# A change to a kernel

A Trainium2 kernel in Tile. Each change is traced through the code before it is run; then its result is given, and at the end why.

## The inputs

From the reference program:

~~~python
D_MODEL = 2048
BATCH = 1
SEQ = 128
DEPTH = 1
DEC_BATCH = 1
DEC_SEQ = 512
PAST_LEN = 256
GRID_W = 64
HEAD_DIM = 128
ATTN_WIDTH = D_MODEL // 2
NA_HEADS = ATTN_WIDTH // HEAD_DIM
POOL_WIDTH = D_MODEL - ATTN_WIDTH
POOL_GROUPS = 4
POOL_GROUP_WIDTH = POOL_WIDTH // POOL_GROUPS
POOL_WINDOWS = (2, 4, 8, 16)
MIX_WIDTH = ATTN_WIDTH + POOL_WIDTH
IN_WIDTH = 3 * ATTN_WIDTH + POOL_WIDTH
WIN_R_MAX = 8
WIN_C = 16
STRIP_C = 2 * WIN_C
Q_BLOCK = 128
D_FF = ((8 * D_MODEL + 3 * 256 - 1) // (3 * 256)) * 256
EPS = 1e-6
NEG = -1e30
kernel_name = "hybrid_natten_poolmix_flow_step"
_drawn_inputs = setup_inputs
def setup_inputs(seed: int = 0) -> dict:
    key = jax.random.key(seed)
    ks = jax.random.split(key, 24)
    f32 = jnp.float32
    def nrm(k, shape, scale):
        return jax.random.normal(k, shape, f32) * scale
    def gain(k, shape):
        return 1.0 + 0.05 * jax.random.normal(k, shape, f32)
    return {
        "x_prompt": nrm(ks[0], (BATCH, SEQ, D_MODEL), 1.0),
        "x_sample": nrm(ks[1], (DEC_BATCH, DEC_SEQ, D_MODEL), 1.0),
        "cache_k": nrm(ks[2], (DEC_BATCH, DEPTH, PAST_LEN, NA_HEADS, HEAD_DIM), 1.0),
        "cache_v": nrm(ks[3], (DEC_BATCH, DEPTH, PAST_LEN, NA_HEADS, HEAD_DIM), 1.0),
        "c": nrm(ks[4], (DEC_BATCH, D_MODEL), 1.0),
        "c_ctx": nrm(ks[5], (D_MODEL,), 1.0),
        "w_ada": nrm(ks[6], (DEPTH, D_MODEL, 6 * D_MODEL), 0.5 * D_MODEL ** -0.5),
        "b_ada": nrm(ks[7], (DEPTH, 6 * D_MODEL), 0.02),
        "norm1_g": gain(ks[8], (DEPTH, D_MODEL)),
        "w_in": nrm(ks[9], (DEPTH, D_MODEL, IN_WIDTH), D_MODEL ** -0.5),
        "q_norm_g": gain(ks[10], (DEPTH, HEAD_DIM)),
        "k_norm_g": gain(ks[11], (DEPTH, HEAD_DIM)),
        "rpb": nrm(ks[12], (DEPTH, NA_HEADS, 2 * WIN_R_MAX - 1, 2 * WIN_C - 1), 0.1),
        "w_pool": nrm(ks[13], (DEPTH, POOL_GROUPS, POOL_GROUP_WIDTH, POOL_GROUP_WIDTH), POOL_GROUP_WIDTH ** -0.5),
        "pool_scale": gain(ks[14], (DEPTH, POOL_WIDTH)),
        "out_norm_attn_g": gain(ks[15], (DEPTH, ATTN_WIDTH)),
        "out_norm_pool_g": gain(ks[16], (DEPTH, POOL_WIDTH)),
        "w_out": nrm(ks[17], (DEPTH, MIX_WIDTH, D_MODEL), MIX_WIDTH ** -0.5),
        "norm2_g": gain(ks[18], (DEPTH, D_MODEL)),
        "w_gate": nrm(ks[19], (DEPTH, D_MODEL, D_FF), D_MODEL ** -0.5),
        "w_up": nrm(ks[20], (DEPTH, D_MODEL, D_FF), D_MODEL ** -0.5),
        "w_down": nrm(ks[21], (DEPTH, D_FF, D_MODEL), D_FF ** -0.5),
    }
def setup_inputs(seed=0):
    import zlib
    import numpy as np
    out = dict(_drawn_inputs(seed))
    spreads = {}
    factors = {'q_norm_g': 7.568,
     'rpb': 7.637,
     'pool_scale': 5.6,
     'out_norm_attn_g': 5.533,
     'out_norm_pool_g': 5.673,
     'norm2_g': 4.224}
    for name, (base, spread) in spreads.items():
        noise = np.random.default_rng([zlib.crc32(name.encode()), seed]).standard_normal(out[name].shape)
        drawn = base * np.exp(spread * noise) if base else spread * noise
        out[name] = __import__('jax').numpy.asarray(drawn.astype(out[name].dtype))
    for name, factor in factors.items():
        out[name] = (out[name] * factor).astype(out[name].dtype)
    return out
~~~

## The kernel

This version passes the check below. Parts that the changes do not touch are left out, as marked.

~~~python
from contextlib import ExitStack
import concourse.bass as bass
import concourse.tile as tile
from concourse import mybir
from concourse.masks import make_identity
from concourse._compat import with_exitstack
F32 = mybir.dt.float32
F32R = mybir.dt.float32r
BF16 = mybir.dt.bfloat16
AF = mybir.ActivationFunctionType
ALU = mybir.AluOpType
AX = mybir.AxisListType
PSUM = bass.MemoryType.PSUM
P = 128
D = 2048
NKT = D // P
NT = 5
TOK = NT * P
HB = TOK // 2
SMP = 512
HEADS = 8
DH = 128
AW = 1024
# ... lines 24 to 26 left out
GRID_W = 64
ROWS = 8
WIN_C = 16
# ... lines 30 to 36 stand in the diff
def tile_hybrid_step(
    ctx: ExitStack,
    tc: tile.TileContext,
# ... lines 40 to 59 left out
    y_sample: bass.AP,
    new_k: bass.AP,
    new_v: bass.AP,
# ... lines 63 to 68 stand in the diff
        if t == NT - 1:
            return dram_ap(prompt, c0, [[D, P], [1, cn]])
        return dram_ap(sample, t * 16 * D + c0, [[D, 16], [GRID_W * D, ROWS], [1, cn]])
    const = ctx.enter_context(tc.tile_pool(name="const", bufs=1))
    dram = ctx.enter_context(tc.tile_pool(name="dram", bufs=1, space=bass.MemoryType.DRAM))
# ... lines 74 to 77 left out
    wp_cm = tc.tile_pool(name="wp", bufs=1)
    wp = wp_cm.__enter__()
    def five(tag):
        return t5.tile([P, 512], F32, tag=("ta", "tb")[tag], name=("ta", "tb")[tag], bufs=5)
# ... lines 82 to 88 left out
    ident = const.tile([P, P], F32, name="ident")
    make_identity(nc, ident)
    ones = const.tile([P, P], F32, name="ones")
# ... lines 92 to 101 left out
    gqk = const.tile([P, 2], F32, name="gqk")
    nc.vector.tensor_scalar(gqk[:, 0:1], vec[:, V_QG : V_QG + 1], DH**-0.5, None, op0=ALU.mult)
    nc.vector.tensor_copy(gqk[:, 1:2], vec[:, V_KG : V_KG + 1])
    ssa = const.tile([P, NT, HEADS], F32, name="ssa")
# ... lines 106 to 109 left out
        hi = [hp.tile([P, TOK], F32R, tag=f"hi{k}", name=f"{which}hi{k}") for k in range(NKT)]
        lo = [hp.tile([P, TOK], F32R, tag=f"lo{k}", name=f"{which}lo{k}") for k in range(NKT)]
        return hi, lo
    def split(raw, lo_eng):
        hi = wp.tile([P, 512], F32R, tag="whi", name="whi", bufs=5)
        lo = wp.tile([P, 512], F32R, tag="wlo", name="wlo", bufs=5)
        nc.scalar.copy(hi, raw)
        lo_eng.tensor_tensor(lo, raw, hi.bitcast(F32), op=ALU.subtract)
        return hi, lo
    def load_raw():
        return wp.tile([P, 1024], F32, tag="raw", name="raw", bufs=3)
    def load_k(w, k0, nk, cols, raw=None):
        raw = load_raw() if raw is None else raw
        r3 = raw.rearrange("p (k n) -> p k n", k=nk)
        at = 0
        for c0, cn in cols:
            nc.sync.dma_start(
                r3[:, :, at : at + cn],
                w[k0 * P : (k0 + nk) * P, c0 : c0 + cn].rearrange("(k p) n -> p k n", p=P),
            )
            at += cn
        return raw
    def mm3(out, xhi, xlo, whi, wlo, first, last):
        mm(out, lhsT=xhi, rhs=whi, start=first, stop=False)
        mm(out, lhsT=xhi, rhs=wlo, start=False, stop=False)
        mm(out, lhsT=xlo, rhs=whi, start=False, stop=last)
# ... lines 136 to 141 left out
        lo_eng.tensor_tensor(lo, h, hi.bitcast(F32), op=ALU.subtract)
    def transpose_h(xn, c0, kt, psum, pool, which, hi, lo, lo_eng):
        ps_s = psum.tile([P, 512], F32, tag="tp", name="ps_s")
        ps_p = psum.tile([P, P], F32, tag="tq", name="ps_p")
        for t in range(4):
            nc.tensor.transpose(ps_s[:, t * P : (t + 1) * P], xn[t][:, c0 : c0 + P], ident)
        nc.tensor.transpose(ps_p, xn[4][:, c0 : c0 + P], ident)
        modulate(which, kt, hi, lo, ps_s, ps_p, pool, lo_eng)
    h_hi, h_lo = alloc_h("h")
    with (
        tc.tile_pool(name="start", bufs=1) as sp,
# ... lines 153 to 189 stand in the diff
                bsc = vec[:, V_BADA + sc_vec * NKT + k0 :][:, :n].unsqueeze(2).broadcast_to([P, n, 2])
                gain = vec[:, v_n + k0 :][:, :n].unsqueeze(2).broadcast_to([P, n, 2])
                dst = gs[which][:, k0 : k0 + n, :]
                nc.vector.tensor_tensor(dst, scale, bsc, op=ALU.add)
                nc.vector.scalar_tensor_tensor(dst, dst, 1.0, gain, op0=ALU.add, op1=ALU.mult)
# ... lines 195 to 201 stand in the diff
        for t in range(NT):
            xt = sp.tile([P, D], F32, tag=f"x{t}", name=f"x{t}")
            nc.sync.dma_start(xt, token_ap(x_sample, x_prompt, t, 0, D))
            junk = sp.tile([P, D], BF16, tag="junk", name="junk")
            nc.scalar.activation(junk, xt, AF.Square, accum_out=ss1[:, t : t + 1])
# ... lines 207 to 232 stand in the diff
                nc.scalar.dma_start(v_s[slot][:, vc], vacc[t][vb])
            nc.scalar.dma_start(new_v[:, vc], vacc[4][vb])
            for t, slot, h0 in ((0, 2, 64), (1, 3, 64), (2, 2, 0), (3, 3, 0)):
                nc.scalar.dma_start(v_s[slot, h0 : h0 + 64, vc], vacc[t][vb][h0 : h0 + 64, :])
    def run(gens):
        for g in gens:
            next(g, None)
    def drain(*gens):
        for g in gens:
            for _ in g:
                pass
    def gemm_in(cols, psum, bg):
        n = sum(cn for _, cn in cols)
        ps = [psum.tile([P, 512], F32, tag="g", name="g", bufs=NT)[:, :n] for _ in range(NT)]
        per = 1024 // n
        for k0 in range(0, NKT, per):
            raw = load_k(w_in, k0, per, cols)
            for i in range(2):
                whi, wlo = split(raw[:, i * 512 : i * 512 + 512], nc.gpsimd)
                for j in range(per // 2):
                    kt = k0 + i * per // 2 + j
                    wc = slice(j * n, j * n + n)
                    for t in range(NT):
                        tk = slice(t * P, (t + 1) * P)
                        mm3(ps[t], h_hi[kt][:, tk], h_lo[kt][:, tk], whi[:, wc], wlo[:, wc], kt == 0, kt == NKT - 1)
                    for g, steps in bg:
                        run([g] * steps)
        return ps
    def to_sbuf(ps):
# ... lines 262 to 272 stand in the diff
            for i in range(2):
                for s in range(2):
                    part, cs = raw[:, i * 512 : i * 512 + 512], c4[:, k0 + i, s : s + 1]
                    if k0 + i == 0:
                        nc.vector.tensor_scalar(acc[:, s, :], part, cs, None, op0=ALU.mult)
                    else:
# ... lines 279 to 287 stand in the diff
            for s in range(2):
                tr = psum.tile([P, 512], F32, tag="o", name="tr")
                for q in range(4):
                    nc.tensor.transpose(tr[:, q * P : (q + 1) * P], acc[:, s, q * P : (q + 1) * P], ident)
                nc.vector.tensor_reduce(
                    red[:, :, s], tr.rearrange("p (c k) -> p c k", c=4), axis=AX.X, op=ALU.add
                )
            if kind == 2:
                bg = vec[:, V_BADA + 5 * NKT + 4 * n :][:, :4].unsqueeze(2).broadcast_to([P, 4, 2])
                nc.vector.tensor_tensor(g2c[:, 4 * n : 4 * n + 4, :], red, bg, op=ALU.add)
            elif kind == 1:
                finish_mod(which, 4 * n, 4, red, None, 3, 4)
            else:
                finish_mod(which, 4 * n, 4, None, red, 3, 4)
# ... lines 302 to 312 stand in the diff
        for g in gens:
            yield from g
    def attention(pair, ev, ap, psum):
        kn_out = new_k.rearrange("p (h d) -> p h d", d=DH)
# ... lines 317 to 330 stand in the diff
            if t == 4:
# ... lines 332 to 368 stand in the diff
            nc.sync.dma_start(vt[:, 0:7, :], v_s[:, :, hc].rearrange("c p d -> p c d"))
            nc.sync.dma_start(vt[:, 7:9, :], cache_v[:, hc].rearrange("(c p) d -> p c d", p=P))
            rt = ap.tile([P, RW], F32, tag="rt", name="rt", bufs=1)
            first = RPB_PAD + head * RPB_H + 7 * 31 + 15 - 16 + RW - 1
            nc.sync.dma_start(rt, dram_ap(rpb, rpb.shape[0] - 1 - first, [[1, 16], [31, 8], [1, RW]]))
            bm = ap.tile([P, 4, 256], F32, tag="bm", name="bm", bufs=1)
# ... lines 375 to 381 left out
            ):
                cols = sn // 8
                src = rt[:, RW - 1 - r0 :]
                src = bass.AP(tensor=src.tensor, offset=src.offset, ap=[list(src.ap[0]), [-1, cols], [-31, 8]])
                nc.gpsimd.tensor_tensor(
                    bm[:, cb, s0 : s0 + sn].rearrange("p (c r) -> p c r", r=8),
                    src,
# ... lines 389 to 438 stand in the diff
    at_cm = tc.tile_pool(name="att", bufs=1)
    ap = at_cm.__enter__()
    cmask = ap.tile([P, 4, 256], F32, name="cmask")
    nc.sync.dma_start(cmask, col_mask)
    kgb = ap.tile([P, DH], F32, name="kgb")
    nc.sync.dma_start(kgb, dram_ap(k_norm_g, 0, [[0, P], [1, DH]]))
    ad_cm = tc.tile_pool(name="ada", bufs=1)
    ad = ad_cm.__enter__()
    units = (
        [lambda p, n=n: ada_rows(2, 0, n, psum, p) for n in range(4)]
        + [lambda p, n=n: ada_cols(2, 1, n, psum, p) for n in range(4)]
# ... lines 450 to 463 stand in the diff
    po = po_cm.__enter__()
    z = [po.tile([P, TOK], F32, name=f"z{e}") for e in range(8)]
    sqs = po.tile([P, TOK], F32, name="sqs")
    rsp = const.tile([P, NT], F32, name="rsp")
    rsa = const.tile([P, NT], F32, name="rsa")
    def split_u(ps):
        n = ps[0].shape[-1]
        out = []
# ... lines 472 to 479 stand in the diff
        for gl in range(u[0][0].shape[-1] // 256):
            g = g0 + gl
# ... lines 482 to 493 left out
            for ct in range(2):
# ... lines 495 to 500 left out
                mm(dp, lhsT=u[4][0][:, cs], rhs=bp, start=True, stop=False)
                mm(dp, lhsT=u[4][1][:, cs], rhs=bp, start=False, stop=True)
                d = po.tile([P, TOK], F32, tag="dT", name="dT", bufs=4)
                nc.vector.tensor_tensor(d[:, 0:SMP], ds, rc[:, 0:SMP], op=ALU.mult)
# ... lines 505 to 510 stand in the diff
                yp = psum.tile([P, P], F32, tag="o", name="yp")
                for ct in range(2):
                    w_ = wpl[:, ct, et * P : et * P + P]
                    mm(ys, lhsT=w_, rhs=dT[ct][:, 0:SMP], start=ct == 0, stop=ct == 1)
# ... lines 515 to 517 left out
                scale = vec[:, V_PS + e : V_PS + e + 1]
                nc.scalar.activation(z[e][:, 0:SMP], ys, AF.Copy, scale=scale)
                nc.scalar.activation(z[e][:, SMP:TOK], yp, AF.Copy, scale=scale)
                if e == 0:
                    nc.gpsimd.tensor_tensor(sqs, z[e], z[e], op=ALU.mult)
                else:
                    sq = po.tile([P, TOK], F32, tag="sq", name="sq", bufs=1)
# ... lines 525 to 530 stand in the diff
        m_lo[kt] = hp.tile([P, TOK], F32R, tag=f"lo{kt}", name=f"mlo{kt}")
        return m_hi[kt], m_lo[kt]
    def attn_merge():
        ss = po.tile([P, NT], F32, name="ssm")
        nc.vector.tensor_reduce(ss, ssa, axis=AX.X, op=ALU.add)
        rstd(rsa, ss, NT, AW)
        yield
        for kt in range(8):
            am = po.tile([P, TOK], F32, tag="am", name="am", bufs=2)
            nc.sync.dma_start(am, a_s[kt])
            hi, lo = merged(kt)
# ... lines 542 to 544 left out
    def pool_merge(e0, e1):
        for e in range(e0, e1):
            gain = vec[:, V_OP + e : V_OP + e + 1]
            hi, lo = merged(8 + e)
# ... lines 549 to 551 left out
    def pool_stats():
        ps = psum.tile([P, NT, 2], F32, tag="o", name="pst")
        for t in range(NT):
            mm(ps[:, t, :], lhsT=sqs[:, t * P : (t + 1) * P], rhs=ones[:, 0:2], start=True, stop=True)
        ss = po.tile([P, NT], F32, name="ssp")
# ... lines 557 to 561 left out
    u_ps = gemm_in([(3 * AW + 512, 256)], psum, [(pool0, 1)])
    drain(pool0)
    pool1 = pooling(2, split_u(u_ps))
    u_ps = gemm_in([(3 * AW + 768, 256)], psum, [(pool1, 1)])
    drain(pool1)
    drain(attn_merge())
    pool2 = chain(pooling(3, split_u(u_ps)), pool_merge(6, 8), pool_stats())
    drain(pool_merge(0, 6))
    def gemm_out(n, k_from, bg):
        ps = [psum.tile([P, 512], F32, tag="g", name="g", bufs=NT) for _ in range(NT)]
        for k0 in range(k_from, k_from + 8, 2):
            raw = load_k(w_out, k0, 2, [(n * 512, 512)])
            for i in range(2):
                kt = k0 + i
                whi, wlo = split(raw[:, i * 512 : i * 512 + 512], nc.gpsimd)
                for t in range(NT):
                    tk = slice(t * P, (t + 1) * P)
# ... lines 579 to 587 left out
    ps = gemm_out(1, 0, [(pool2, 1)])
    drain(pool2)
    po_cm.__exit__(None, None, None)
    op_cm = tc.tile_pool(name="outp", bufs=1)
# ... lines 592 to 598 stand in the diff
        bb = pool.tile([P, 512], F32, tag="gbias", name="gbias", bufs=1)
        nc.sync.dma_start(bb, dram_ap(b_ada, v * D + n * 512, [[0, P], [1, 512]]))
        for s in range(2):
# ... lines 602 to 615 stand in the diff
                tiles = [op.tile([P, 512], F32, tag="xo", name="xo", bufs=NT) for _ in range(NT)]
            else:
                tiles = [five(n // 2) for _ in range(NT)]
# ... lines 619 to 627 stand in the diff
            nc.sync.dma_start(x2_s[t][:, n * 512 : n * 512 + 512], x2[n][t])
    drain(ada2)
    rs2 = const.tile([P, NT], F32, name="rs2")
    nc.vector.tensor_reduce(rs2, ss2, axis=AX.X, op=ALU.add)
# ... lines 632 to 638 left out
    fin = ctx.enter_context(tc.tile_pool(name="fin", bufs=1, reuse_waits="tile"))
    hop_cm = tc.tile_pool(name="hop", bufs=1, reuse_waits="tile")
# ... lines 641 to 655 stand in the diff
        f = pool.tile([P, 8, P], F32, tag="wf", name="wf", bufs=wf_bufs)
        nc.sync.dma_start(f[:, 4:8, :].rearrange("p s n -> p (s n)").rearrange("p (k n) -> p k n", k=2), src)
        tt = lambda o, a, b, op: nc.gpsimd.tensor_tensor(f[:, o, :], f[:, a, :], f[:, b, :], op=op)
        tt(0, 7, 5, ALU.add)
# ... lines 660 to 662 left out
        hi = pool.tile([P, 7, P], F32R, tag="xhi", name="xhi", bufs=bufs)
        lo = pool.tile([P, 7, P], F32R, tag="xlo", name="xlo", bufs=bufs)
# ... lines 665 to 670 left out
        for b, (xs, ys) in zip(ps, PRODUCTS):
# ... lines 672 to 674 left out
    def combine(ps, c):
        p1, p6, p5, p7, p3, p4, p2 = ps
        add = lambda o, a, b: nc.vector.tensor_tensor(o, a, b, op=ALU.add)
# ... lines 678 to 686 left out
    h_op = [
        (hop.tile([P, 7, HB], F32R, name=f"hop_hi{k}"), hop.tile([P, 7, HB], F32R, name=f"hop_lo{k}"))
        for k in range(8)
    ]
    def norm2(k, xa, xb, tag, bufs):
        c0 = (k % 4) * P
        f = full_f()
        pr = psum.tile([P, 512], F32, tag=tag, name="n2p", bufs=bufs)
        for j, xn in ((0, xa), (1, xb)):
            kt = k + 8 * j
# ... lines 697 to 708 left out
        for j, xn in ((0, xa), (1, xb)):
            kt = k + 8 * j
            d = f[:, 4 + 2 * j : 6 + 2 * j, :].rearrange("p s n -> p (s n)")
            nc.tensor.transpose(pr[:, j * P : (j + 1) * P], xn[4][:, c0 : c0 + P], ident)
            nc.vector.tensor_scalar(
                d[:, SMP:TOK],
                pr[:, j * P : (j + 1) * P],
                gs[2][:, kt, 1:2],
                sh[2][:, kt, 1:2],
# ... lines 718 to 727 stand in the diff
            src = w.rearrange("(h k p) n -> p k h n", h=2, p=P)[:, k, :, pair * 256 : pair * 256 + 256]
            products(ps, x_operands(src, *where), h_op[k], k == 0, k == 7)
            yield
# ... lines 731 to 734 left out
    for n, tag in ((1, 0), (3, 1)):
        tiles = [five(tag) for _ in range(NT)]
        for t in range(NT):
            nc.sync.dma_start(tiles[t], x2_s[t][:, n * 512 : n * 512 + 512])
# ... lines 739 to 744 stand in the diff
    drain(gate)
    tw_cm.__exit__(None, None, None)
    t5_cm.__exit__(None, None, None)
    gu = ctx.enter_context(tc.tile_pool(name="gu", bufs=1, side="right", reuse_waits="tile"))
    def four():
        return [gu.tile([P, HB], F32, tag="c", name="c", bufs=8) for _ in range(4)]
    for pair in range(NPAIR):
        if pair:
            ps = banks()
            drain(gate_or_up(w_gate, pair, ps, gu, 3, 3))
# ... lines 755 to 758 left out
        ps = banks()
        drain(gate_or_up(w_up, pair, ps, gu, 3, 3))
        c = four()
        combine(ps, c)
        for q in range(4):
            nc.vector.tensor_tensor(c[q], c[q], sg[q], op=ALU.mult)
# ... lines 765 to 776 stand in the diff
            for i in range(2):
                d = acc[j][:, 2 * i : 2 * i + 2, :].rearrange("p s n -> p (s n)")
                kt = 2 * j + i
                for s, sl in ((0, slice(0, SMP)), (1, slice(SMP, TOK))):
                    nc.scalar.activation(d[:, sl], d[:, sl], AF.Copy, scale=g2c[:, kt, s : s + 1])
        for t in range(NT):
            xt = dp.tile([P, 512], F32, tag="xt", name="xt", bufs=4)
            nc.sync.dma_start(xt, x2_s[t][:, j2 * 512 : j2 * 512 + 512])
            tr = psum.tile([P, 512], F32, tag="x", name="ytr", bufs=1)
            for q in range(4):
                j, i = 2 * j2 + q // 2, q % 2
                d = acc[j][:, 2 * i : 2 * i + 2, :].rearrange("p s n -> p (s n)")
                nc.tensor.transpose(tr[:, q * P : (q + 1) * P], d[:, t * P : (t + 1) * P], ident)
            nc.vector.tensor_tensor(xt, tr, xt, op=ALU.add)
# ... lines 791 to 803 stand in the diff
            else:
                c = four()
                combine(ps, c)
# ... lines 807 to 814 stand in the diff
    t = np.arange(SMP)
    order = np.array([r * GRID_W + cb * 16 + jj for cb in range(4) for jj in range(16) for r in range(ROWS)])
    mask = np.full((P, 4, 256), -1e30, np.float32)
    for cb in range(4):
        half = lambda tl, h: [tl * 16 + h * 8 + j for j in range(8)]
# ... lines 820 to 822 left out
        for jj in range(16):
            st = min(max(cb * 16 + jj - WIN_C // 2, 0), GRID_W - WIN_C)
            mask[jj * 8 : jj * 8 + 8, cb, (cols >= st) & (cols < st + WIN_C)] = 0.0
    rc = np.zeros((4, TOK), np.float32)
    def band(n, w):
        i = np.arange(n)
        lo, hi = np.clip(i - w // 2, 0, n), np.clip(i + w // 2, 0, n)
# ... lines 830 to 841 left out
def kernel(**inputs):
# ... lines 843 to 849 left out
        axis=1,
# ... lines 851 to 876 left out
    for name, a in given:
        a = np.ascontiguousarray(a)
        arrays[f"in_{name}_dram"] = a
        args.append(nc.dram_tensor(f"in_{name}_dram", a.shape, mybir.dt.from_np(a.dtype), kind="ExternalInput").ap())
    flat = [(P, D), (SMP, D), (P, AW), (P, AW)]
    for k, (shape, dtype) in enumerate(_OUTS):
        args.append(nc.dram_tensor(f"out_{k}_dram", flat[k], mybir.dt.from_np(np.dtype(dtype)), kind="ExternalOutput").ap())
# ... lines 884 to 887 left out
~~~

## The check

Each version is built for the chip and then run in the instruction-level simulator with its race detector on. The run must end, and the outputs must be finite and agree with the reference within bounds. A version can fail by a data race, a semaphore race, a deadlock, NaN or inf, wrong values, a read of memory that it has not written, or a refusal by the build. The simulator fills memory that was never written with NaN and refuses most reads of bytes that still belong to an earlier tile. Tile gives a tile its slot at its first write; tiles of one tag take their slots in the order in which the code first writes them, while other ready work may be reordered; a deadlock over slots is found when the kernel is built.

## Change 1, to the kernel above

~~~diff
--- before.py
+++ after.py
@@ -30,7 +30,7 @@
 POOL_WINDOWS = (2, 4, 8, 16)
 RPB_H = 15 * 31
 RPB_PAD = 16
-ADA_SPLIT = 9
+ADA_SPLIT = 10
 RW = 265
 V_BADA, V_C, V_CC, V_N1, V_N2, V_OA, V_OP, V_PS, V_QG, V_KG, V_COUNT = 0, 96, 112, 128, 144, 160, 168, 176, 184, 185, 186
 @with_exitstack
@@ -63,6 +63,7 @@
 ):
     nc = tc.nc
     mm = nc.tensor.matmul
+    ctx.enter_context(tc.manual_schedule(engines={mybir.EngineType.PE}))
     def dram_ap(ap, offset, pattern):
         return bass.AP(tensor=ap.tensor, offset=ap.offset + offset, ap=pattern)
     def token_ap(sample, prompt, t, c0, cn):
@@ -153,37 +154,42 @@
         tc.tile_pool(name="start_ps", bufs=1, space=PSUM) as pp,
     ):
         vacc = [[five(vb) for vb in range(2)] for _ in range(NT)]
-        def ada_start(b):
-            k0 = 2 * b
+        def ada_start(k0, n):
+            m = n * P
             acc = pp.tile([P, 512], F32, tag="ada", name="acc", bufs=1)
             for kk in range(NKT // 2):
-                raw = sp.tile([P, 2, 512], F32, tag="araw", name="araw", bufs=4)
+                raw = sp.tile([P, 2, 2 * m], F32, tag="araw", name="araw", bufs=4)
                 for half, c0 in ((0, D + k0 * P), (1, k0 * P)):
                     nc.sync.dma_start(
-                        raw[:, :, half * 256 : half * 256 + 256],
-                        w_ada[2 * kk * P : 2 * (kk + 1) * P, c0 : c0 + 256].rearrange("(k p) n -> p k n", p=P),
+                        raw[:, :, half * m : half * m + m],
+                        w_ada[2 * kk * P : 2 * (kk + 1) * P, c0 : c0 + m].rearrange("(k p) n -> p k n", p=P),
                     )
                 for i in range(2):
                     kt = 2 * kk + i
                     j = kt % 4
                     mm(
-                        acc[32 * j : 32 * j + 32, :],
+                        acc[32 * j : 32 * j + 32, 0 : 2 * m],
                         lhsT=c4[:, kt, :],
                         rhs=raw[:, i, :],
                         start=kt < 4,
                         stop=kt >= NKT - 4,
                         tile_position=(0, 32 * j),
                     )
+                yield
             au = sp.tile([P, 512], F32, tag="au", name="au", bufs=2)
-            nc.scalar.copy(au, acc)
+            nc.scalar.copy(au[:, 0 : 2 * m], acc[:, 0 : 2 * m])
+            yield
             tr = pp.tile([P, 512], F32, tag="ada", name="tr", bufs=1)
-            for q in range(4):
+            for q in range(2 * n):
                 nc.tensor.transpose(tr[:, q * P : (q + 1) * P], au[:, q * P : (q + 1) * P], ident)
             red = sp.tile([P, 4, 2], F32, tag="red", name="red", bufs=2)
             nc.vector.tensor_reduce(
-                red, tr.rearrange("p (c j s) -> p c s j", c=4, j=4)[:, :, 0:2, :], axis=AX.X, op=ALU.add
+                red[:, 0 : 2 * n, :],
+                tr[:, 0 : 2 * m].rearrange("p (c j s) -> p c s j", c=2 * n, j=4)[:, :, 0:2, :],
+                axis=AX.X,
+                op=ALU.add,
             )
-            finish_mod(1, k0, 2, red[:, 0:2, :], red[:, 2:4, :], 0, 1)
+            finish_mod(1, k0, n, red[:, 0:n, :], red[:, n : 2 * n, :], 0, 1)
         def finish_mod(which, k0, n, scale, shift, sh_vec, sc_vec):
             v_n = V_N1 if which == 1 else V_N2
             if scale is not None:
@@ -195,7 +201,7 @@
             if shift is not None:
                 bsh = vec[:, V_BADA + sh_vec * NKT + k0 :][:, :n].unsqueeze(2).broadcast_to([P, n, 2])
                 nc.vector.tensor_tensor(sh[which][:, k0 : k0 + n, :], shift, bsh, op=ALU.add)
-        ada_start(0)
+        blocks = [(0, 1), (1, 1)] + [(k, 2) for k in range(2, NKT, 2)]
         xn = []
         ss1 = sp.tile([P, NT], F32, name="ss1")
         rs1 = sp.tile([P, NT], F32, name="rs1")
@@ -207,26 +213,35 @@
             rstd(rs1[:, t : t + 1], ss1[:, t : t + 1], 1, D)
             nc.vector.tensor_scalar(xt, xt, rs1[:, t : t + 1], None, op0=ALU.mult)
             xn.append(xt)
-        ada_start(1)
-        for b in range(NKT // 2):
-            for kt in (2 * b, 2 * b + 1):
-                transpose_h(xn, kt * P, kt, pp, sp, 1, h_hi[kt], h_lo[kt], nc.vector)
-            if b + 2 < NKT // 2:
-                ada_start(b + 2)
+        def turn(kt):
+            transpose_h(xn, kt * P, kt, pp, sp, 1, h_hi[kt], h_lo[kt], nc.gpsimd)
+        for _ in ada_start(*blocks[0]):
+            pass
+        turn(0)
+        for b, (k0, n) in enumerate(blocks):
+            more = b + 1 < len(blocks)
+            ahead = ada_start(*blocks[b + 1]) if more else iter(())
+            group = 0
             for vb in range(2):
-                raw = load_k(w_in, 2 * b, 2, [(2 * AW + vb * 512, 512)])
-                ws = [split(raw[:, i * 512 : i * 512 + 512], nc.gpsimd) for i in range(2)]
+                raw = load_k(w_in, k0, n, [(2 * AW + vb * 512, 512)], load_raw()[:, 0 : n * 512])
+                ws = [split(raw[:, i * 512 : i * 512 + 512], nc.gpsimd) for i in range(n)]
                 for t in range(NT):
                     tk = slice(t * P, (t + 1) * P)
                     ps = pp.tile([P, 512], F32, tag="g", name="g", bufs=4)
-                    for i in range(2):
-                        kt = 2 * b + i
-                        mm3(ps, h_hi[kt][:, tk], h_lo[kt][:, tk], *ws[i], i == 0, i == 1)
+                    for i in range(n):
+                        kt = k0 + i
+                        mm3(ps, h_hi[kt][:, tk], h_lo[kt][:, tk], *ws[i], i == 0, i == n - 1)
                     dst = vacc[t][vb]
                     if b == 0:
                         nc.scalar.copy(dst, ps)
                     else:
                         nc.vector.tensor_tensor(dst, ps, dst, op=ALU.add)
+                    for _ in range((2, 2, 2, 3, 0, 1, 0, 0, 0, 0)[group]):
+                        next(ahead, None)
+                    if more and group >= 8:
+                        for kt in range(*{(8, 1): (0, 1), (9, 1): (1, 1), (8, 2): (0, 1), (9, 2): (1, 2)}[group, blocks[b + 1][1]]):
+                            turn(blocks[b + 1][0] + kt)
+                    group += 1
         for vb in range(2):
             vc = slice(vb * 512, vb * 512 + 512)
             for t, slot in enumerate((0, 1, 4, 5, 6)):
@@ -262,11 +277,12 @@
         out = []
         for t in range(NT):
             ev = five(0)
-            nc.scalar.copy(ev, ps[t])
+            with tc.high_priority():
+                nc.scalar.copy(ev, ps[t])
             out.append(ev)
         return out
     def ada_unit(col0, psum, pool, done):
-        acc = pool.tile([P, 2, 512], F32, tag="aacc", name="aacc", bufs=1)
+        acc = pool.tile([P, 2, 512], F32, tag="aacc", name="aacc", bufs=2)
         for k0 in range(0, NKT, 2):
             raw = pool.tile([P, 1024], F32, tag="araw", name="araw", bufs=2)
             load_k(w_ada, k0, 2, [(col0, 512)], raw)
@@ -279,9 +295,23 @@
                         nc.vector.scalar_tensor_tensor(
                             acc[:, s, :], part, cs, acc[:, s, :], op0=ALU.mult, op1=ALU.add
                         )
-            if k0 == NKT - 2:
-                done(acc)
             yield
+        yield lambda: done(acc)
+    def ada_chain(units):
+        due = []
+        for unit in units:
+            for step in unit:
+                if callable(step):
+                    due.append([3, step])
+                    continue
+                yield
+                due = [[n - 1, f] for n, f in due]
+                while due and due[0][0] <= 0:
+                    due.pop(0)[1]()
+        for _ in range(3):
+            yield
+        for _, f in due:
+            f()
     def ada_cols(which, kind, n, psum, pool):
         def done(acc):
             red = pool.tile([P, 4, 2], F32, tag="red2", name="red2", bufs=1)
@@ -302,11 +332,19 @@
         return ada_unit((3 + kind) * D + n * 512, psum, pool, done)
     def ada_rows(v, slot, n, psum, pool):
         def done(acc):
+            ps = psum.tile([P, 512], F32, tag="o", name="gr")
             for s in range(2):
-                ps = psum.tile([P, 512], F32, tag="o", name="gr")
-                mm(ps, lhsT=ones, rhs=acc[:, s, :], start=True, stop=True)
-                row = pool.tile([1, 512], F32, tag="grow", name="grow", bufs=1)
-                nc.scalar.copy(row, ps[0:1, :])
+                mm(
+                    ps[32 * s : 32 * s + 32, :],
+                    lhsT=ones[:, 0:32],
+                    rhs=acc[:, s, :],
+                    start=True,
+                    stop=True,
+                    tile_position=(0, 32 * s),
+                )
+            for s in range(2):
+                row = acc[32 * s : 32 * s + 1, s, :]
+                nc.scalar.copy(row, ps[32 * s : 32 * s + 1, :])
                 nc.sync.dma_start(g_s[slot + s : slot + s + 1, n * 512 : n * 512 + 512], row)
         return ada_unit(v * D + n * 512, psum, pool, done)
     def chain(*gens):
@@ -317,14 +355,12 @@
         qT = [ap.tile([P, TOK], F32, tag=f"qT{i}", name=f"qT{i}", bufs=2) for i in range(2)]
         kT = [ap.tile([P, 7, P], F32, tag=f"kT{i}", name=f"kT{i}", bufs=2) for i in range(2)]
         ckT = ap.tile([P, 2, 256], F32, tag="ckT", name="ckT", bufs=1)
-        ck = ap.tile([P, 2, 2, DH], F32, tag="ck", name="ck", bufs=1)
-        nc.sync.dma_start(ck, cache_k[:, 2 * pair * DH : (2 * pair + 2) * DH].rearrange("(c p) (h d) -> p c h d", p=P, d=DH))
-        for t in range(NT):
+        for n, t in enumerate((4, 0, 1, 2, 3)):
             e3 = ev[t].rearrange("p (c d) -> p c d", d=DH)
-            sq = five(1).rearrange("p (c d) -> p c d", d=DH)
-            nc.gpsimd.tensor_tensor(sq, e3, e3, op=ALU.mult)
+            sq = five(1)
+            nc.scalar.activation(sq, ev[t], AF.Square)
             ss = ap.tile([P, 4], F32, tag="ss", name="ss", bufs=2)
-            nc.vector.tensor_reduce(ss, sq, axis=AX.X, op=ALU.add)
+            nc.vector.tensor_reduce(ss, sq.rearrange("p (c d) -> p c d", d=DH), axis=AX.X, op=ALU.add)
             rs = ap.tile([P, 4], F32, tag="rs", name="rs", bufs=2)
             rstd(rs, ss, 4, DH)
             nc.vector.tensor_tensor(e3, e3, rs.unsqueeze(2).broadcast_to([P, 4, DH]), op=ALU.mult)
@@ -332,37 +368,41 @@
                 kn = ap.tile([P, 2, DH], F32, tag="kn", name="kn", bufs=1)
                 nc.vector.tensor_tensor(kn, e3[:, 2:4, :], kgb.unsqueeze(1).broadcast_to([P, 2, DH]), op=ALU.mult)
                 nc.sync.dma_start(kn_out[:, 2 * pair : 2 * pair + 2, :], kn)
-            yield
-        tr = psum.tile([P, 512], F32, tag="tp", name="tr")
-        for i in range(2):
-            for c in range(2):
-                nc.tensor.transpose(tr[:, (2 * i + c) * P : (2 * i + c + 1) * P], ck[:, c, i, :], ident)
-        nc.scalar.copy(ckT.rearrange("p h n -> p (h n)"), tr)
-        tr = psum.tile([P, 512], F32, tag="tp", name="tr")
-        for c in range(4):
-            nc.tensor.transpose(tr[:, c * P : (c + 1) * P], ev[4][:, c * DH : (c + 1) * DH], ident)
-        for i in range(2):
-            nc.vector.tensor_scalar(qT[i][:, SMP:TOK], tr[:, i * P : (i + 1) * P], gqk[:, 0:1], None, op0=ALU.mult)
-            nc.vector.tensor_scalar(kT[i][:, 6, :], tr[:, (2 + i) * P : (3 + i) * P], gqk[:, 1:2], None, op0=ALU.mult)
+            if n == 1:
+                yield
+        ck = five(1).rearrange("p (c h d) -> p c h d", c=2, h=2)
+        nc.sync.dma_start(ck, cache_k[:, 2 * pair * DH : (2 * pair + 2) * DH].rearrange("(c p) (h d) -> p c h d", p=P, d=DH))
+        vts, bms, ats = [], [], []
         yield
-        for i in range(2):
+        kg = gqk[:, 1:2]
+        def prompt_and_cache():
+            tr = psum.tile([P, 512], F32, tag="tp", name="tr")
+            for i in range(2):
+                for c in range(2):
+                    nc.tensor.transpose(tr[:, (2 * i + c) * P : (2 * i + c + 1) * P], ck[:, c, i, :], ident)
+            nc.scalar.copy(ckT.rearrange("p h n -> p (h n)"), tr)
+            tr = psum.tile([P, 512], F32, tag="o", name="tr")
+            for c in range(4):
+                nc.tensor.transpose(tr[:, c * P : (c + 1) * P], ev[4][:, c * DH : (c + 1) * DH], ident)
+            for i in range(2):
+                nc.scalar.activation(qT[i][:, SMP:TOK], tr[:, i * P : (i + 1) * P], AF.Copy, scale=gqk[:, 0:1])
+                nc.scalar.activation(kT[i][:, 6, :], tr[:, (2 + i) * P : (3 + i) * P], AF.Copy, scale=kg)
+        def turn_qk(i, k_tag):
             tr = psum.tile([P, 512], F32, tag="tp", name="tr")
             for t in range(4):
                 nc.tensor.transpose(tr[:, t * P : (t + 1) * P], ev[t][:, i * DH : (i + 1) * DH], ident)
             nc.scalar.activation(qT[i][:, 0:SMP], tr, AF.Copy, scale=gqk[:, 0:1])
-            yield
-            tr = psum.tile([P, 512], F32, tag="tp", name="tr")
+            tr = psum.tile([P, 512], F32, tag=k_tag, name="tr")
             for t in range(4):
                 nc.tensor.transpose(tr[:, t * P : (t + 1) * P], ev[t][:, (2 + i) * DH : (3 + i) * DH], ident)
-            kg = gqk[:, 1:2]
-            nc.vector.tensor_scalar(kT[i][:, 0:2, :], tr[:, 0:256].rearrange("p (t k) -> p t k", t=2), kg, None, op0=ALU.mult)
-            nc.vector.tensor_scalar(kT[i][:, 4:6, :], tr[:, 256:512].rearrange("p (t k) -> p t k", t=2), kg, None, op0=ALU.mult)
+            t2 = tr.rearrange("p (h t k) -> p h t k", h=2, t=2)
+            nc.vector.tensor_scalar(kT[i][:, 0:2, :], t2[:, 0], kg, None, op0=ALU.mult)
+            nc.scalar.activation(kT[i][:, 4:6, :], t2[:, 1], AF.Copy, scale=kg)
             t4 = tr.rearrange("p (t h k) -> p t h k", t=4, h=2)
             m4 = kT[i][:, 2:4, :].rearrange("p t (h k) -> p t h k", h=2)
             nc.vector.tensor_scalar(m4[:, :, 0, :], t4[:, 2:4, 0, :], kg, None, op0=ALU.mult)
-            nc.vector.tensor_scalar(m4[:, :, 1, :], t4[:, 0:2, 1, :], kg, None, op0=ALU.mult)
-            yield
-        for i in range(2):
+            nc.scalar.activation(m4[:, :, 1, :], t4[:, 0:2, 1, :], AF.Copy, scale=kg)
+        def load_head(i):
             head = 2 * pair + i
             hc = slice(head * DH, (head + 1) * DH)
             vt = ap.tile([P, 9, DH], F32, tag="vt", name="vt", bufs=2)
@@ -389,50 +429,84 @@
                     cmask[:, cb, s0 : s0 + sn].rearrange("p (c r) -> p c r", r=8),
                     op=ALU.add,
                 )
-            at = ap.tile([P, NT, DH], F32, tag="at", name="at", bufs=1)
-            yield
-            for t in range(NT):
-                tk = slice(t * P, (t + 1) * P)
-                if t < 4:
-                    s0 = (0, 1, 3, 4)[t]
-                    n, chunks = 512, (s0, s0 + 1, 7, 8)
-                    sps = psum.tile([P, 512], F32, tag="s", name="sps")
-                    mm(sps[:, 0:256], lhsT=qT[i][:, tk], rhs=kT[i][:, s0 : s0 + 2, :], start=True, stop=True)
-                    mm(sps[:, 256:512], lhsT=qT[i][:, tk], rhs=ckT[:, i, :], start=True, stop=True)
-                    nc.vector.tensor_tensor(sps[:, 0:256], sps[:, 0:256], bm[:, t, :], op=ALU.add)
-                else:
-                    n, chunks = 128, (6,)
-                    sps = psum.tile([P, 512], F32, tag="s", name="sps")
-                    mm(sps[:, 0:128], lhsT=qT[i][:, tk], rhs=kT[i][:, 6, :], start=True, stop=True)
-                st = ap.tile([P, 4], F32, tag="st", name="st", bufs=2)
-                nc.vector.tensor_reduce(st[:, 0:1], sps[:, :n], axis=AX.X, op=ALU.max, negate=True)
-                pr = five(1)
-                nc.scalar.activation(pr[:, :n], sps[:, :n], AF.Exp, bias=st[:, 0:1], accum_out=st[:, 1:2])
-                nc.vector.reciprocal(st[:, 2:3], st[:, 1:2])
-                yield
-                tr = psum.tile([P, 512], F32, tag="tp", name="tr")
-                for c in range(n // P):
-                    nc.tensor.transpose(tr[:, c * P : (c + 1) * P], pr[:, c * P : (c + 1) * P], ident)
-                pt = five(1)
-                nc.scalar.copy(pt[:, :n], tr[:, :n])
-                ops = psum.tile([P, P], F32, tag="o", name="ops")
-                for c, slot in enumerate(chunks):
-                    mm(ops, lhsT=pt[:, c * P : (c + 1) * P], rhs=vt[:, slot, :], start=c == 0, stop=c == len(chunks) - 1)
-                nc.vector.tensor_scalar(at[:, t, :], ops, st[:, 2:3], None, op0=ALU.mult)
-                yield
+            vts.append(vt)
+            bms.append(bm)
+            ats.append(ap.tile([P, NT, DH], F32, tag="at", name="at", bufs=1))
+        units = [(i, t) for i in range(2) for t in range(NT)]
+        stat, prob, chunk = {}, {}, {}
+        def scores(u):
+            i, t = units[u]
+            tk = slice(t * P, (t + 1) * P)
+            sps = psum.tile([P, 512], F32, tag="s", name="sps")
+            if t < 4:
+                s0 = (0, 1, 3, 4)[t]
+                n, chunk[u] = 512, (s0, s0 + 1, 7, 8)
+                mm(sps[:, 0:256], lhsT=qT[i][:, tk], rhs=kT[i][:, s0 : s0 + 2, :], start=True, stop=True)
+                mm(sps[:, 256:512], lhsT=qT[i][:, tk], rhs=ckT[:, i, :], start=True, stop=True)
+                nc.vector.tensor_tensor(sps[:, 0:256], sps[:, 0:256], bms[i][:, t, :], op=ALU.add)
+            else:
+                n, chunk[u] = 128, (6,)
+                mm(sps[:, 0:128], lhsT=qT[i][:, tk], rhs=kT[i][:, 6, :], start=True, stop=True)
+            st = ap.tile([P, 4], F32, tag="st", name="st", bufs=4)
+            nc.vector.tensor_reduce(st[:, 0:1], sps[:, :n], axis=AX.X, op=ALU.max, negate=True)
+            pr = five(1)
+            nc.scalar.activation(pr[:, :n], sps[:, :n], AF.Exp, bias=st[:, 0:1], accum_out=st[:, 1:2])
+            nc.vector.reciprocal(st[:, 2:3], st[:, 1:2])
+            stat[u], prob[u] = st, pr
+        def turn_p(u):
+            n = len(chunk[u])
+            tr = psum.tile([P, 512], F32, tag="tp", name="tr")
+            for c in range(n):
+                nc.tensor.transpose(tr[:, c * P : (c + 1) * P], prob[u][:, c * P : (c + 1) * P], ident)
+            pt = five(1)
+            nc.scalar.copy(pt[:, : n * P], tr[:, : n * P])
+            prob[u] = pt
+        def values(u):
+            i, t = units[u]
+            ops = psum.tile([P, P], F32, tag="o", name="ops")
+            for c, slot in enumerate(chunk[u]):
+                mm(
+                    ops,
+                    lhsT=prob[u][:, c * P : (c + 1) * P],
+                    rhs=vts[i][:, slot, :],
+                    start=c == 0,
+                    stop=c == len(chunk[u]) - 1,
+                )
+            nc.vector.tensor_scalar(ats[i][:, t, :], ops, stat[u][:, 2:3], None, op0=ALU.mult)
+            if t == 4:
+                sq = ap.tile([P, NT, DH], F32, tag="sqa", name="sqa", bufs=1)
+                nc.gpsimd.tensor_tensor(sq, ats[i], ats[i], op=ALU.mult)
+                nc.vector.tensor_reduce(ssa[:, :, 2 * pair + i], sq, axis=AX.X, op=ALU.add)
+        def turn_out(i):
+            head = 2 * pair + i
             gain = vec[:, V_OA + head : V_OA + head + 1]
             aT = ap.tile([P, TOK], F32, tag="aT", name="aT", bufs=1)
             tr = psum.tile([P, 512], F32, tag="tp", name="tr")
             for t in range(4):
-                nc.tensor.transpose(tr[:, t * P : (t + 1) * P], at[:, t, :], ident)
+                nc.tensor.transpose(tr[:, t * P : (t + 1) * P], ats[i][:, t, :], ident)
             nc.scalar.activation(aT[:, 0:SMP], tr, AF.Copy, scale=gain)
             tr = psum.tile([P, P], F32, tag="o", name="trp")
-            nc.tensor.transpose(tr, at[:, 4, :], ident)
+            nc.tensor.transpose(tr, ats[i][:, 4, :], ident)
             nc.vector.tensor_scalar(aT[:, SMP:TOK], tr, gain, None, op0=ALU.mult)
             nc.sync.dma_start(a_s[head], aT)
-            sq = ap.tile([P, NT, DH], F32, tag="sqa", name="sqa", bufs=1)
-            nc.gpsimd.tensor_tensor(sq, at, at, op=ALU.mult)
-            nc.vector.tensor_reduce(ssa[:, :, head], sq, axis=AX.X, op=ALU.add)
+        prompt_and_cache()
+        yield
+        turn_qk(0, "s")
+        load_head(0)
+        yield
+        for step in range(13):
+            if step == 0:
+                turn_qk(1, "o")
+            if step == 4:
+                load_head(1)
+            if step in (7, 12):
+                turn_out(step // 12)
+            if 0 <= step - 2 < 10:
+                values(step - 2)
+            if 0 <= step - 1 < 10:
+                turn_p(step - 1)
+            if step < 10:
+                scores(step)
             yield
     ps_cm = tc.tile_pool(name="in_ps", bufs=1, space=PSUM)
     psum = ps_cm.__enter__()
@@ -450,14 +524,16 @@
         + [lambda p, n=n: ada_cols(2, 0, n, psum, p) for n in range(4)]
         + [lambda p, n=n: ada_cols(2, 2, n, psum, p) for n in range(4)]
     )
-    ada1 = chain(*[u(ad) for u in units[:ADA_SPLIT]])
-    att = iter(())
+    ada1 = ada_chain([u(ad) for u in units[:ADA_SPLIT]])
+    atts = []
     for pair in range(4):
-        ps = gemm_in([(2 * pair * DH, 256), (AW + 2 * pair * DH, 256)], psum, [(att, 2), (ada1, 1)])
-        drain(att)
-        att = attention(pair, to_sbuf(ps), ap, psum)
-    u_ps = gemm_in([(3 * AW, 512)], psum, [(att, 2), (ada1, 1)])
-    drain(att, ada1)
+        ps = gemm_in([(2 * pair * DH, 256), (AW + 2 * pair * DH, 256)], psum, [(g, 1) for g in atts] + [(ada1, 1)])
+        drain(*atts)
+        atts = [attention(pair, to_sbuf(ps), ap, psum)]
+        run(atts)
+        run(atts)
+    u_ps = gemm_in([(3 * AW, 512)], psum, [(atts[0], 1), (ada1, 1)])
+    drain(*atts, ada1)
     ad_cm.__exit__(None, None, None)
     at_cm.__exit__(None, None, None)
     po_cm = tc.tile_pool(name="pool", bufs=1)
@@ -472,8 +548,9 @@
         for t in range(NT):
             hi = po.tile([P, 512], F32R, tag=f"uh{t}", name="uh")[:, :n]
             lo = po.tile([P, 512], F32R, tag=f"ul{t}", name="ul")[:, :n]
-            nc.scalar.copy(hi, ps[t])
-            nc.vector.tensor_tensor(lo, ps[t], hi.bitcast(F32), op=ALU.subtract)
+            with tc.high_priority():
+                nc.scalar.copy(hi, ps[t])
+                nc.vector.tensor_tensor(lo, ps[t], hi.bitcast(F32), op=ALU.subtract)
             out.append((hi, lo))
         return out
     def pooling(g0, u):
@@ -505,6 +582,7 @@
                 nc.vector.tensor_tensor(d[:, SMP:TOK], dp, rc[:, SMP:TOK], op=ALU.mult)
                 dT.append(d)
                 yield
+                yield
             for et in range(2):
                 e = 2 * g + et
                 ys = psum.tile([P, 512], F32, tag="tp", name="ys")
@@ -525,6 +603,8 @@
                     nc.gpsimd.tensor_tensor(sq, z[e], z[e], op=ALU.mult)
                     nc.gpsimd.tensor_tensor(sqs, sqs, sq, op=ALU.add)
                 yield
+                if et:
+                    yield
     m_hi, m_lo = [None] * NKT, [None] * NKT
     def merged(kt):
         m_hi[kt] = hp.tile([P, TOK], F32R, tag=f"hi{kt}", name=f"mhi{kt}")
@@ -592,7 +672,7 @@
     op = op_cm.__enter__()
     ad_cm = tc.tile_pool(name="ada2", bufs=1)
     ad = ad_cm.__enter__()
-    ada2 = chain(*[u(ad) for u in units[ADA_SPLIT:]])
+    ada2 = ada_chain([u(ad) for u in units[ADA_SPLIT:]])
     ss2 = op.tile([P, NT, 4], F32, name="ss2")
     def gate_tile(pool, slot, v, n, tag, bufs):
         g = pool.tile([P, 2, 512], F32, tag=tag, name=tag, bufs=bufs)
@@ -602,14 +682,15 @@
             nc.sync.dma_start(g[:, s, :], g_s[slot + s : slot + s + 1, n * 512 : n * 512 + 512].broadcast_to([P, 512]))
             nc.gpsimd.tensor_tensor(g[:, s, :], g[:, s, :], bb, op=ALU.add)
         return g
-    def residual(ps, n, rs, gt):
+    def residual(ps, n, rs, gt, eng):
         for t in range(NT):
             xs = x2[n][t]
             tmp = op.tile([P, 512], F32, tag="otmp", name="otmp", bufs=2)
-            nc.vector.scalar_tensor_tensor(
-                tmp, ps[t], rs[:, t : t + 1], gt[:, t // 4, :], op0=ALU.mult, op1=ALU.mult
-            )
-            nc.vector.tensor_tensor(xs, xs, tmp, op=ALU.add)
+            with tc.high_priority():
+                nc.vector.scalar_tensor_tensor(
+                    tmp, ps[t], rs[:, t : t + 1], gt[:, t // 4, :], op0=ALU.mult, op1=ALU.mult
+                )
+                eng.tensor_tensor(xs, xs, tmp, op=ALU.add)
     for n in (1, 3, 0, 2):
         if n != 1:
             if n == 3:
@@ -619,9 +700,9 @@
             x2[n] = load_x(n, tiles)
             ps = gemm_out(n, 0, [(ada2, 1)])
         gt = gate_tile(op, 0, 2, n, "g1t", 2)
-        residual(ps, n, rsa, gt)
+        residual(ps, n, rsa, gt, nc.gpsimd)
         ps = gemm_out(n, 8, [(ada2, 1)])
-        residual(ps, n, rsp, gt)
+        residual(ps, n, rsp, gt, nc.vector if n == 2 else nc.gpsimd)
         for t in range(NT):
             jk = op.tile([P, 512], BF16, tag="ojk", name="ojk", bufs=1)
             nc.scalar.activation(jk, x2[n][t], AF.Square, accum_out=ss2[:, t, n : n + 1])
@@ -641,15 +722,16 @@
     hop = hop_cm.__enter__()
     tw_cm = tc.tile_pool(name="tw", bufs=1, reuse_waits="tile")
     tw = tw_cm.__enter__()
-    psum = ctx.enter_context(tc.tile_pool(name="ff_ps", bufs=1, space=PSUM))
+    psum = ctx.enter_context(tc.tile_pool(name="ff_ps", bufs=1, space=PSUM, reuse_waits="tile"))
     def full_f():
         return fin.tile([P, 8, HB], F32, tag="f", name="f", bufs=2)
-    def y_operands(f, hi, lo):
-        sub = lambda o, a, b: nc.gpsimd.tensor_tensor(f[:, o, :], f[:, a, :], f[:, b, :], op=ALU.subtract)
+    def y_sums(f, eng):
+        sub = lambda o, a, b: eng.tensor_tensor(f[:, o, :], f[:, a, :], f[:, b, :], op=ALU.subtract)
         sub(0, 7, 6)
         sub(1, 5, 0)
         sub(2, 5, 7)
         sub(3, 4, 1)
+    def y_split(f, hi, lo):
         nc.scalar.copy(hi, f[:, 0:7, :])
         nc.vector.tensor_tensor(lo, f[:, 0:7, :], hi.bitcast(F32), op=ALU.subtract)
     def x_operands(src, pool, bufs, wf_bufs):
@@ -718,10 +800,14 @@
                 op0=ALU.mult,
                 op1=ALU.add,
             )
-        y_operands(f, *h_op[k])
+        y_sums(f, nc.gpsimd)
+        y_split(f, *h_op[k])
     def scaled(tiles):
         for t in range(NT):
-            nc.vector.tensor_scalar(tiles[t], tiles[t], rs2[:, t : t + 1], None, op0=ALU.mult)
+            if t % 2:
+                nc.scalar.activation(tiles[t], tiles[t], AF.Copy, scale=rs2[:, t : t + 1])
+            else:
+                nc.vector.tensor_scalar(tiles[t], tiles[t], rs2[:, t : t + 1], None, op0=ALU.mult)
         return tiles
     def gate_or_up(w, pair, ps, *where):
         for k in range(8):
@@ -739,6 +825,8 @@
         second.append(scaled(tiles))
     ps = banks()
     gate = gate_or_up(w_gate, 0, ps, tw, 2, 2)
+    next(gate)
+    next(gate)
     for k in range(4, 8):
         norm2(k, *second, "x", 1)
         next(gate)
@@ -765,12 +853,15 @@
             nc.sync.dma_start(f_s[pair][:, q, :], c[q])
     hop_cm.__exit__(None, None, None)
     dp = ctx.enter_context(tc.tile_pool(name="down", bufs=1, reuse_waits="tile"))
-    def d_operands(p):
+    def y_prepare(p):
         f = full_f()
         nc.sync.dma_start(f[:, 4:8, :], f_s[p])
+        y_sums(f, nc.vector)
+        return f
+    def y_finish(f):
         hi = dp.tile([P, 7, HB], F32R, tag="ohi", name="ohi", bufs=5)
         lo = dp.tile([P, 7, HB], F32R, tag="olo", name="olo", bufs=5)
-        y_operands(f, hi, lo)
+        y_split(f, hi, lo)
         return hi, lo
     def finish(j2):
         for j in (2 * j2, 2 * j2 + 1):
@@ -791,13 +882,23 @@
             nc.sync.dma_start(token_ap(y_sample, y_prompt, t, j2 * 512, 512), xt)
     acc = [None] * 8
     groups = ((0, 4), (4, 8), (8, 12), (12, 16), (16, 19), (19, 22))
+    ready = [y_finish(y_prepare(p)) for p in range(*groups[0])]
     for gi, (p0, p1) in enumerate(groups):
-        ys = [d_operands(p) for p in range(p0, p1)]
+        ys, ready, raw = ready, [], []
+        after = list(range(*groups[gi + 1])) if gi + 1 < len(groups) else []
         for j in range(8):
             ps = banks()
             for p in range(p0, p1):
                 src = w_down[2 * p * P : (2 * p + 2) * P, j * 256 : j * 256 + 256].rearrange("(k p) n -> p k n", p=P)
                 products(ps, x_operands(src, gu, 3, 3), ys[p - p0], p == p0, p == p1 - 1)
+                if j == 7 and raw:
+                    ready.append(y_finish(raw.pop(0)))
+                    if after:
+                        raw.append(y_prepare(after.pop(0)))
+            if j == 3 and after:
+                ready.append(y_finish(y_prepare(after.pop(0))))
+            if j in (4, 5) and after:
+                raw.append(y_prepare(after.pop(0)))
             if gi == 0:
                 acc[j] = dp.tile([P, 4, HB], F32, name=f"acc{j}")
                 combine(ps, [acc[j][:, q, :] for q in range(4)])
@@ -807,8 +908,13 @@
                 for q in range(4):
                     eng = nc.gpsimd if q % 2 else nc.vector
                     eng.tensor_tensor(acc[j][:, q, :], acc[j][:, q, :], c[q], op=ALU.add)
-            if gi == len(groups) - 1 and j % 2:
-                finish(j // 2)
+            if gi == len(groups) - 1 and j in (2, 4, 6):
+                finish(j // 2 - 1)
+        while raw:
+            ready.append(y_finish(raw.pop(0)))
+            if after:
+                raw.append(y_prepare(after.pop(0)))
+    finish(3)
 _OUTS = [((1, 128, 2048), "float32"), ((1, 512, 2048), "float32"), ((1, 1, 128, 8, 128), "float32"), ((1, 1, 128, 8, 128), "float32")]
 def _constants():
     import numpy as np
~~~

### Trace

**Step 1. The diff in order.**
- `ADA_SPLIT` 9 to 10: one more of the 16 `units` goes into `ada1`.
- `manual_schedule` on the tensor engine: its queue keeps code order.
- `ada_start` becomes a generator over `(k0, n)`: PSUM tag `ada`, `au`, `red`, `araw`.
- Start loop: `blocks`, `turn`, the `next(ahead)` table, `load_raw()[:, 0 : n * 512]`, low halves on gpsimd.
- `to_sbuf`, `split_u`, `residual`: `high_priority`; `residual` also takes an engine.
- `ada_unit`, `ada_chain`, `ada_rows`: `aacc` bufs 2, `done` deferred, `grow` gone, two 32-column tiles.
- `attention`: squares on scalar, `ck` in `five(1)`, pipelined units, `st` bufs 4, tags `s` and `o` for transposes.
- `pooling`: more yields.
- `ff_ps` gets `reuse_waits`; `y_operands` splits in two; `scaled` alternates engines; `gate` gets a head start of two.
- Down projection: prefetched `ready`/`raw`, shifted `finish`.

**Step 2. What fixed tensor order implies.** If the tensor queue keeps code order, a slot deadlock needs a tile whose first write is coded before the last access of the tile it replaces. The main changed tags are tested for this below.

**Step 3. `ada_start`.** Eight yields from `kk`, one after the copy, then the tail: ten `next` calls. The table `(2, 2, 2, 3, 0, 1, 0, 0, 0, 0)` sums to 10. Group 3 brings the count to 9, so the copy is issued; group 5 issues the transposes, the reduce and `finish_mod`. `turn` starts at group 8, so `gs` and `sh` are written first. Tag `ada`, bufs 1: `acc` is last read by the copy, before `tr`; the next `acc` comes a block later.

For n=1: m=128 and `acc[..., 0:256]`. `tr[:, 0:256]` splits as c=2, j=4, s=32, and the reduce gives [P,2,2] into `red[:, 0:2, :]`. Half 0 loads from `D + k0 * P`, the scale, matching `red[:, 0:n, :]`. The four column tiles each start in their own quadrant (kt 0 to 3), and the Trainium skill's PSUM page clears written-bits per bank and quadrant, so no start clears another tile's sum. Only written columns of `au` are read.

**Step 4. Are all 16 h tiles made before use?** `turn(0)` precedes the loop. Block (0,1) looks ahead to (1,1): group 8 gives range(0,1), `turn(1)`; group 9 gives range(1,1), nothing. Block (1,1) looks to (2,2): `turn(2)`, `turn(3)`. Block (12,2) gives `turn(14)` and `turn(15)`; the last has `more` false. The `raw` slice with k=1 is [P,1,512], fully loaded. In `modulate`, `h` spans 640 columns built from two PSUM tiles and is now read by gpsimd, so it must be an SBUF tile; its creating line is left out. Gpsimd already writes F32R from `split`.

**Step 5. Deferred `done`.** A unit's callable enters `due` at 3 after its eight steps. Steps 1, 2 and 3 of the next unit count it down, and it runs after step 3. `acc` of unit u+2 is first written eight steps after unit u+1 began, so two slots suffice. The tail runs what remains, and both chains are drained.

In `ada_rows`, `ones[:, 0:32]` over 128 rows writes quadrants 0 and 1 of one bank, each with its own start. The copies write `acc[0, 0, :]` and `acc[32, 1, :]`, after both matmuls in the code; Tile sees the overlap and orders write after read. Partitions agree on both sides. `g_s` rows come from units 0 to 3, inside `ada1`.

**Step 6. Space in the attention phase.** `aacc` adds 4096 bytes per partition; `ck` (2048) and `grow` (2048, reserved on all partitions) go; `st` grows by two 32-byte slots, so the net is 64 bytes. The visible sum: hp 81920, t5 20480, wp 32768, att about 54592, ada about 16416, total 206176. Visible const items add some 1.3 KiB, against about 208 KiB. Some const lines are left out, so the total is not certain; the change is only 64 bytes.

**Step 7. Attention slots.** Tag `tb`, five slots: `sq` five times, `ck`, then pr0, pt0, pr1, pt1, pr2, pt2. pt2 takes pr0's slot; pr0's last reader is `turn_p(0)`, two steps earlier. `ck` is last read in `prompt_and_cache`, before pr0.

`st`: written at step u, last read at u+2, three live of four. `bm`, one slot: `load_head(1)` at step 4 follows `scores(3)`, the last reader; step 4's unit is t=4 and reads none. `at`, one slot: `values(4)` at step 6 completes head 0; step 7 runs `turn_out(0)` before `values(5)` first writes the second. `turn_out(1)` at step 12 follows `values(9)` at step 11. `scores(5)` needs `qT[1]`, made at step 0.

Does PSUM tag `s`, `tp` or `o` self-block? Within a step the order is values, turn_p, scores; each earlier holder's reader is a vector or scalar instruction already in the code. `turn_qk(0, "s")` precedes `scores(0)`. No cycle.

**Step 8. Attention values.** The order (4, 0, 1, 2, 3) normalises every `ev` before the transposes. `t2[:, 0]` is tiles 0 and 1, `t2[:, 1]` tiles 2 and 3, as the old slices 0:256 and 256:512. All four slices of `kT[i]` plus slot 6 are written. `sqa` reads `ats[i]` when t=4, after t=0 to 3. Two engines read one `tr` bank; Tile serialises the two engines' same-bank accesses within a tile.

**Step 9. Middle phases.** `residual` on gpsimd adds `xs` and `tmp`, both SBUF; PSUM is read by vector only. The extra `pooling` yields only move points, and each generator is drained. `gate`: steps 0 and 1 use `h_op` 0 and 1 made earlier; step 4 comes after `norm2(6)`, and the drain gives 6 and 7.

**Step 10. Down projection.** `ohi`/`olo`, five slots. Group 0 holds four; j=3 takes the fifth; j=4 and 5 fill both `f` slots. At j=7, after the products of p0, the sixth operand takes ys[0], whose last reader was just issued; then an `f` is prepared in the freed slot. After p1 and p2 the rest finish: `ready` is 4. Group 1 begins on slots 4, 0, 1, 2, and j=3 takes slot 3, idle. Group 3 to 4: three operands, finished at j=3, p0 and p1. The last group has `after` empty. `finish(0)` at j=2 reads `acc` 0 and 1, both complete; `finish(3)` is after the loop.

**Step 11. `reuse_waits="tile"` on PSUM.** Could a new bank be written before an old tile's reader ends? Other pools carry the option, but the Trainium skill does not say how it acts. This stays an open risk.

**Step 12. Weighing.** No printed line gives a fault. The riskiest new access is the sixth `ohi` write at j=7, closed by its place after `products(...)` of p0. Remaining doubts are the PSUM reuse option and unseen lines; if one bites, a deadlock or race is likeliest. A pass is forecast.

Verdict before the run: it passes the check (chance of passing: 83 in 100).

### Result

The version passed the check.

## Why change 1 passed

A near version deadlocked:

~~~text
DeadlockException: Deadlock detected!
Tile rt_3355 (needed by I-3356, InstDMACopy from kernel.py::413) is waiting for a slot of tag 'rt' (without tag= or offset=, a tile's tag is its name) of pool 'att' (bufs=1); all of that tag's slots are held by rt_3117.
Tile bm_3119 (needed by I-3120, InstTensorTensor from kernel.py::426) is waiting for a slot of tag 'bm' (without tag= or offset=, a tile's tag is its name) of pool 'att' (bufs=1); all of that tag's slots are held by bm_2549.
[cut]
~~~

From that version to this one:

~~~diff
--- before.py
+++ after.py
@@ -356,6 +356,4 @@
         kT = [ap.tile([P, 7, P], F32, tag=f"kT{i}", name=f"kT{i}", bufs=2) for i in range(2)]
         ckT = ap.tile([P, 2, 256], F32, tag="ckT", name="ckT", bufs=1)
-        ck = five(1).rearrange("p (c h d) -> p c h d", c=2, h=2)
-        nc.sync.dma_start(ck, cache_k[:, 2 * pair * DH : (2 * pair + 2) * DH].rearrange("(c p) (h d) -> p c h d", p=P, d=DH))
         for n, t in enumerate((4, 0, 1, 2, 3)):
             e3 = ev[t].rearrange("p (c d) -> p c d", d=DH)
@@ -373,4 +371,6 @@
             if n == 1:
                 yield
+        ck = five(1).rearrange("p (c h d) -> p c h d", c=2, h=2)
+        nc.sync.dma_start(ck, cache_k[:, 2 * pair * DH : (2 * pair + 2) * DH].rearrange("(c p) (h d) -> p c h d", p=P, d=DH))
         vts, bms, ats = [], [], []
         yield
@@ -495,9 +495,11 @@
         load_head(0)
         yield
-        for step in range(14):
+        for step in range(13):
             if step == 0:
                 turn_qk(1, "o")
             if step == 4:
                 load_head(1)
+            if step in (7, 12):
+                turn_out(step // 12)
             if 0 <= step - 2 < 10:
                 values(step - 2)
@@ -506,6 +508,4 @@
             if step < 10:
                 scores(step)
-            if step in (8, 13):
-                turn_out(step // 13)
             yield
     ps_cm = tc.tile_pool(name="in_ps", bufs=1, space=PSUM)
~~~

The riskiest place is the one-slot tag `at`. The rule comes from the check's text, the code and the message: a tile takes its slot at its first write, tensor work keeps code order under `manual_schedule`, and a slot frees only after its tile's last access.

Here `values(5)`, the first writer of head 1's `at`, runs at step 7, after `if step in (7, 12):` has issued `turn_out(0)`, the last tensor reader of head 0's.

In the near version `turn_out(0)` came at the end of step 8. At step 7 the `tensor_scalar` of `values(5)` needed the `at` slot, held until `turn_out(0)`. At step 8 the matmuls of `values(6)` needed PSUM tag `o`, which has one slot, still held by the result that this `tensor_scalar` had to read. `turn_out(0)` stood behind those matmuls in tensor order: a cycle.

The message shows `rt` and `bm`, not `at`; the rest is cut. They fit as consequences, likely: `scores(8)`, also behind `values(6)`, never reads head 1's `bm` (likely `bm_2549`), so the next pair's `bm_3119` waits, `rt_3117` stays unread and `rt_3355` waits.

The early place of `ck` alone, not run, closes no cycle in the printed lines: its transposes need no later square.

On a chip. No chip run of this version is shown, and a pass in the simulator leaves that open.

The trace in hindsight. Step 7 decided it: "step 7 runs `turn_out(0)` before `values(5)` first writes the second" is the exact order that the near version broke, and step 2 states the general rule. Step 7 does not spell out how tag `o` and tensor order would have closed the cycle. The sums recount: 10 `next` calls, 206176 bytes in step 6, four `ready` operands in step 10. Steps 4 (`modulate`), 6 (const) and 9 (the earlier `h_op`) lean partly on left-out lines. The pass settles the space doubt for this build, and the open `reuse_waits` doubt of step 11 in the simulator only.

To carry over. When a loop is software-pipelined on an engine kept in code order, check for each one-slot tag that the old tile's last reader is issued before the new tile's first writer, and that no one-slot PSUM result waiting on that writer blocks the reader.
